# A change to a kernel

A Trainium2 kernel in raw Bass. Each change is traced through the code before it is run; then its result is given, and at the end why.

## The inputs

From the reference program:

~~~python
D_MODEL = 1024
BATCH = 1
SEQ = 256
DEPTH = 2
D_MIX = D_MODEL
SSD_WIDTH = D_MIX // 2
SSD_HEAD_DIM = 64
SSD_HEADS = SSD_WIDTH // SSD_HEAD_DIM
SSD_GROUPS = 2
SSD_STATE = 64
SSD_CONV = 4
SSD_CONV_DIM = SSD_WIDTH + 2 * SSD_GROUPS * SSD_STATE
SSD_CHUNK = 128
DT_MIN = 0.001
DT_MAX = 0.1
HGRN_WIDTH = D_MIX // 4
HGRN_HEAD_DIM = 64
HGRN_HEADS = HGRN_WIDTH // HGRN_HEAD_DIM
HGRN_CHUNK = 16
GATE_FLOOR = 1e-30
RET_WIDTH = D_MIX // 4
RET_HEAD_DIM = 64
RET_HEADS = RET_WIDTH // RET_HEAD_DIM
RET_CHUNK = 128
ROPE_BASE = 10000.0
IN_WIDTHS = (SSD_WIDTH, SSD_CONV_DIM, SSD_HEADS,
             HGRN_WIDTH, HGRN_WIDTH, HGRN_WIDTH, HGRN_WIDTH,
             RET_WIDTH, RET_WIDTH, RET_WIDTH, RET_WIDTH)
D_IN = SSD_WIDTH + SSD_CONV_DIM + SSD_HEADS + 4 * HGRN_WIDTH + 4 * RET_WIDTH
N_GROUPS = 4
EXPERTS_PER_GROUP = 8
N_EXPERTS = N_GROUPS * EXPERTS_PER_GROUP
TOP_K = 2
D_EXPERT = D_MODEL // 4
ADA_SCALE = 0.5
EPS = 1e-6
N_MIXERS = 2
N_A = (DEPTH + 1) // 2
def setup_inputs(seed=0):
    out = dict(first_inputs(seed))
    for name, value in second_inputs(seed + 1).items():
        if name != "x":
            out[name + "_2"] = value
    return out
def setup_inputs(seed=0):
    import zlib
    import numpy as np
    out = dict(_drawn_inputs(seed))
    spreads = {}
    factors = {'norm_ffn_g': 2.729,
     'conv_b': 3.522,
     'ssd_norm_g': 4.012,
     'hgrn_lower_bounds': 6.0,
     'hgrn_norm_g': 6.261,
     'b_grp': 5.473,
     'b_exp': 3.978,
     'ffn_conv_b_2': 6.947,
     'rg_conv_b_2': 4.184,
     'rg_ba_2': 51.11,
     'rg_bx_2': 21.554,
     'gla_b_alpha_2': 8.0}
    for name, (base, spread) in spreads.items():
        noise = np.random.default_rng([zlib.crc32(name.encode()), seed]).standard_normal(out[name].shape)
        drawn = base * np.exp(spread * noise) if base else spread * noise
        out[name] = jnp.asarray(drawn.astype(out[name].dtype))
    for name, factor in factors.items():
        out[name] = (out[name] * factor).astype(out[name].dtype)
    return out
~~~

## The kernel

This version passes the check below. Parts that the changes do not touch are left out, as marked.

~~~python
from contextlib import ExitStack
import numpy as np
import concourse.bass as bass
from concourse import mybir
F32 = mybir.dt.float32
U32 = mybir.dt.uint32
ALU = mybir.AluOpType
ACT = mybir.ActivationFunctionType
AX = mybir.AxisListType
P = 128
D = 1024
T = 256
KT = D // P
DEPTH = 2
EPS = 1e-6
SSD_HEADS, SSD_GROUPS, SSD_CONV = 8, 2, 4
HEAD = 64
HG_HEADS = RET_HEADS = 4
N_GROUPS, PER_GROUP = 4, 8
# ... lines 20 to 25 stand in the diff
D_FF = ((8 * D // 3 + 127) // 128) * 128
FT = D_FF // P
FFN_CONV = 3
TRI = T + P
LEVELS = [1, 2, 4, 8, 16, 32, 64]
BIG = 1e30
GROUP_SLOTS = 128
N_SLOTS = N_GROUPS * GROUP_SLOTS
COLS = {
    "c": 8, "c_2": 8, "final_g": 8, "zero": 1, "one": 1, "eps": 1,
    "norm_mix_g": 8 * DEPTH, "norm_ffn_g": 8 * DEPTH, "b_ada": 48 * DEPTH, "b_ada_2": 48 * DEPTH,
    "norm_g_2": 8 * 4 * DEPTH,
    "conv_w": 6 * SSD_CONV * DEPTH, "conv_b": 6 * DEPTH, "ssd_d": 4 * DEPTH, "ssd_norm_g": 4 * DEPTH,
    "dt_bias": DEPTH, "a_log": DEPTH, "hgrn_lb": 2 * DEPTH, "hgrn_norm_g": 2 * DEPTH,
    "b_route": 36 * DEPTH, "w_route": KT * 36 * DEPTH,
    "ffn_conv_w": 2 * FT * FFN_CONV * DEPTH, "ffn_conv_b": 2 * FT * DEPTH,
    "rg_conv_w": KT * RG_CONV, "rg_conv_b": KT, "rg_ba": KT, "rg_bx": KT, "rg_lambda": KT,
# ... lines 43 to 54 left out
def chunk_sizes():
    out = {}
    for l in range(DEPTH):
# ... lines 58 to 63 left out
        out.update({("ffn_up", l, i): 4096 for i in range(FT // 2)})
        out.update({("ffn_down", l, i): FT * P for i in range(KT)})
    out.update({("rg_in", 0, i): 4096 for i in range(4)})
    out.update({("rg_gates", 0, 0): 4096})
    out.update({("rg_out", 0, i): 4096 for i in range(2)})
    out.update({("gla_in", 0, i): 4096 for i in range(6)})
    out.update({("gla_out", 0, i): 4096 for i in range(2)})
    return out
class Engine:
# ... lines 73 to 75 left out
    def last(self):
        return (self.sem, self.count)
    def do(self, emit, *after):
        waits = [a for a in after if a is not None] + self.held
        self.held = []
        if self.in_order:
            waits.append(self.last())
        self.count += 1
        self.steps.append(([w for w in waits if w[1] > 0], emit))
        return (self.sem, self.count)
    def pad_to(self, count):
        assert count >= self.count, (count, self.count)
        if count > self.count:
            sem, now = self.sem, self.count
            self.steps.append(([(sem, now)], ("pad", count - now)))
# ... lines 91 to 109 left out
    def wait(self, eng, waits, passed):
        for sem, value in waits:
# ... lines 112 to 117 left out
            else:
                passed.append((sem, value))
def two_stacks_kernel(nc, weights, table, x_in, out):
    with ExitStack() as ctx:
# ... lines 122 to 134 left out
        rstd = sb("rstd", T)
        rstd_tmp = sb("rstd_tmp", T)
# ... lines 137 to 139 left out
        banks = [ctx.enter_context(nc.psum_tensor(f"bank{i}", [P, 512], F32)) for i in range(8)]
# ... lines 141 to 143 left out
        PE = Engine(sem("s_tensor"), False)
        V = Engine(sem("s_vector"), True)
        S = Engine(sem("s_scalar"), True)
        G = Engine(sem("s_gpsimd"), True)
        TABLE, X_IN = (s_table, 16), (s_x, 16)
        def col(name, i=0, n=1, parts=P):
            o = OFFSET[name] + i
            return tab[0:parts, o:o + n]
        def join():
            ends = [e.last() for e in (PE, V, S, G)]
            for e in (PE, V, S, G):
                e.held = e.held + ends
# ... lines 156 to 168 left out
        def tt(e, o, a, b, op, *after):
            return e.do(lambda g: g.tensor_tensor(o, a, b, op), *after)
        def ts(e, o, a, s1, s2, op0, op1, *after):
            if s2 is None:
                return e.do(lambda g: g.tensor_scalar(o, a, s1, None, op0), *after)
            return e.do(lambda g: g.tensor_scalar(o, a, s1, s2, op0, op1), *after)
        def stt(o, a, s, b, op0, op1, *after):
            return V.do(lambda g: g.scalar_tensor_tensor(out=o, in0=a, scalar=s, in1=b, op0=op0, op1=op1), *after)
        def recip(o, a, *after):
            return V.do(lambda g: g.reciprocal(o, a), *after)
        def act(o, a, func, *after, scale=1.0, bias=None):
            b = bias if bias is not None else 0.0
            if bias is None and func != ACT.Copy:
                b = col("zero", parts=a.shape[0])
                if a.shape[0] != P:
                    pass
            return S.do(lambda g: g.activation(o, a, func, bias=b, scale=scale), *after)
        def copy(e, o, a, *after):
            if e is S:
                return S.do(lambda g: g.activation(o, a, ACT.Copy, bias=0.0, scale=1.0), *after)
            return e.do(lambda g: g.tensor_copy(o, a), *after)
# ... lines 190 to 211 left out
        def weight(name, l, i):
            k = taken[0]
            if k == len(order):
                place_chunk((name, l, i))
            assert order[k] == (name, l, i), (order[k], name, l, i)
            taken[0] += 1
            start, n, _ = where[k]
            return ring[:, start:start + n], (s_ring[k % RING_UNITS], 16 * (k // RING_UNITS + 1)), k
        class Banks:
            def __init__(self, ids):
                self.ids, self.n, self.free = ids, 0, {i: None for i in ids}
            def take(self):
                i = self.ids[self.n % len(self.ids)]
                self.n += 1
                return i, banks[i], self.free[i]
# ... lines 227 to 229 left out
        def features(*args, **kw):
            run(feature_steps(*args, **kw))
        def tokens(*args, **kw):
            run(token_steps(*args, **kw))
        def chunk_features(name, l, i, *args, **kw):
            yield from feature_steps(*(args[0:1] + weight(name, l, i) + args[1:]), **kw)
        def chunk_tokens(name, l, i, *args, **kw):
            yield from token_steps(*(args[0:1] + weight(name, l, i) + args[1:]), **kw)
        def feature_steps(rot, w, landed, chunk, ncols, rhs, nk, evacuate, ready=None):
# ... lines 239 to 241 left out
            for m0 in range(0, tiles, 2):
                i, bank, free = rot.take()
                ms = [m for m in (m0, m0 + 1) if m < tiles]
                def emit(g, ms=ms, bank=bank):
                    for m in ms:
                        width = min(P, ncols - m * P)
                        for k in range(nk):
                            ins = g.matmul(bank[0:width, (m - ms[0]) * T:(m - ms[0] + 1) * T],
                                           wv[:, k, m * P:m * P + width], rhs[:, k, :],
                                           start=(k == 0), stop=(k == nk - 1))
                    return ins
                done = PE.do(emit, landed, free, ready)
                if m0 + 2 >= tiles:
                    consumed_step(chunk, done)
                rot.free[i] = evacuate(m0, bank[:, 0:len(ms) * T].rearrange("p (a t) -> p a t", t=T), done)
                yield
        def token_steps(rot, w, landed, chunk, rhs, evacuate, ready=None):
            wv = w.rearrange("p (k n) -> p k n", k=KT)
            for b in range(2):
                i, bank, free = rot.take()
                def emit(g, b=b, bank=bank):
                    for k in range(KT):
                        ins = g.matmul(bank[:, :], rhs[:, k, b * P:(b + 1) * P], wv[:, k, :],
                                       start=(k == 0), stop=(k == KT - 1))
                    return ins
                done = PE.do(emit, landed, free, ready)
                if b == 1:
                    consumed_step(chunk, done)
                rot.free[i] = evacuate(b, bank[:, :], done)
                yield
        def inverse_rms(src, tiles, ones, sq, bank, width, *after):
            for k in tiles:
                if k % 2:
                    q = act(sq[:, k, :], src[:, k, :], ACT.Square, *after)
                else:
# ... lines 277 to 284 stand in the diff
        def modulated_norm(mod, gain, shift_at, scale_at):
            join()
            a = Arena()
            sq = a.take(KT, T)
            gain1 = small[:, 0:8]
            g1 = stt(gain1, mod[:, scale_at:scale_at + 8], col("one"), gain, ALU.add, ALU.mult)
            r = inverse_rms(x, list(range(KT)), ones, sq, banks[0], D)
            for k in range(KT):
                m = stt(h[:, k, :], x[:, k, :], gain1[:, k:k + 1], rstd[:, :], ALU.mult, ALU.mult, r)
                last = act(h[:, k, :], h[:, k, :], ACT.Identity, m, bias=mod[:, shift_at + k:shift_at + k + 1])
            return last
        class Modulations:
# ... lines 297 to 301 left out
            def step(self):
                if self.begun == len(self.chunks):
                    return
                name, l, i, c_at, bias = self.chunks[self.begun]
                self.add_bias()
                w, landed, chunk = weight(name, l, i)
                wv = w.rearrange("p (k n) -> p k n", k=KT)
                p = self.begun % 2
                acc = ada_acc[:, 512 * p:512 * p + 512]
                for k in range(KT):
                    c_k = c_act[:, c_at + k:c_at + k + 1]
                    if k == 0:
                        done = ts(V, acc, wv[:, k, :], c_k, None, ALU.mult, None, landed, self.acc_free[p])
                    else:
                        done = stt(acc, wv[:, k, :], c_k, acc, ALU.mult, ALU.add)
                consumed_step(chunk, done)
                self.sum_rows()
                self.scaled = (acc, p, 4 * self.begun, bias, done)
                self.begun += 1
            def sum_rows(self):
                if self.scaled is not None:
                    acc, p, dst, bias, done = self.scaled
                    bank = self.bank
                    def emit(g):
                        for m in range(4):
                            ins = g.matmul(bank[:, m:m + 1], acc[:, m * P:(m + 1) * P], col("one"),
# ... lines 328 to 330 left out
                    self.summed = (bank, dst, bias, self.acc_free[p])
                    self.scaled = None
            def add_bias(self):
                if self.summed is not None:
                    bank, dst, bias, done = self.summed
                    self.bank_free = tt(V, mods[:, dst:dst + 4], bank[:, 0:4], bias, ALU.add, done)
                    self.summed = None
            def through(self, layer, chunks):
                while self.begun < 12 * layer + chunks:
                    self.step()
# ... lines 341 to 350 left out
        class Background:
            def __init__(self, *steps):
                self.steps = list(steps)
            def step(self, n=1):
                while n and self.steps:
                    try:
                        next(self.steps[0])
                        n -= 1
                    except StopIteration:
                        self.steps.pop(0)
            def finish(self):
                while self.steps:
                    self.step()
# ... lines 364 to 368 left out
        def leveled_scores(q, k, cum, heads, nt, a, rot, beside, *after):
            scores = a.take(4, TRI)
# ... lines 371 to 379 left out
            def products(lhs, rhs, off_diagonal, *wait):
                out = []
                for members, blocks in groups:
# ... lines 383 to 398 left out
                    for at_, b in enumerate(blocks):
                        width = len(members) * P
                        out.append((members, b, i, bank[:, at_ * width:(at_ + 1) * width], done))
                return out
            def place(blocks, mask):
                for members, b, i, data, done in blocks:
                    m0, step, count = members[0], (members[1] - members[0]), len(members)
                    cols = P if mask is None else b * T
                    dst = scores[:, m0:m0 + step * (count - 1) + 1:step, cols:cols + P]
                    data = data.rearrange("p (n t) -> p n t", t=P)
                    if mask is None:
                        rot.free[i] = copy(V, dst, data, done)
# ... lines 411 to 415 left out
            def views(n):
                seg = dict(n=nt * T // (2 * halves[n]), t=2 * halves[n])
                flat = [v.rearrange("p n t -> p (n t)").rearrange("p (n t) -> p n t", **seg) for v in (cum, q, k)]
                return flat + [expo2[:, n % 2, :].rearrange("p (n t) -> p n t", **seg),
                               both2[:, n % 2, :].rearrange("p (n t) -> p n t", **seg)]
            def exponents(n):
# ... lines 422 to 424 left out
                tt(V, ev[:, :, 0:half], mid, cv[:, :, 0:half], ALU.subtract, *after)
                d = tt(V, ev[:, :, half:], cv[:, :, half:], mid, ALU.subtract)
                return act(expo2[:, n % 2, :], expo2[:, n % 2, :], ACT.Exp, d)
# ... lines 428 to 435 left out
            for n in range(len(halves)):
# ... lines 437 to 442 left out
                read[n % 2] = PE.last()
                e = e_next
                beside()
            place(waiting, mask)
            return scores, V.last()
        def head_norm_gate(src_bank, dst, gain, ones_m, width, gate, sq, o, sum_bank, tiles, *after):
            for n in tiles:
                s = copy(S, o[:, n, :], src_bank[:, n, :], *after)
            for n in tiles:
# ... lines 452 to 461 stand in the diff
                           for i in range(12)])
        ada.bank = banks[2]
        def ada_until(layer):
            if ada.begun < 12 * layer:
                ada.step()
        def token_mixer(l, mod, h_ready):
            join()
            a = Arena()
            mixed = a.take(KT, T)
            conv = a.take(6, T)
            silu_z, sig_hg, silu_rg = a.take(4, T), a.take(2, T), a.take(2, T)
            v_tok, xs_tok = a.take(2, 512), a.take(2, 512)
            hq, hk, cum_f = a.take(2, T), a.take(2, T), a.take(2, T)
            rq, rk = a.take(2, T), a.take(2, T)
            dt_u, dt_e, dt, cum = a.take(T), a.take(T), a.take(T), a.take(T)
            log_f, ones_row = a.take(2, T), a.take(T)
            V.do(lambda g: g.memset(ones_row, 1.0))
            rot, pair = Banks([0, 1]), Banks([6, 7])
            def convolve(base):
                def evacuate(m0, bank, done):
# ... lines 482 to 488 stand in the diff
                            f = stt(conv[:, m, d:], bank[:, j, 0:T - d], w(tap), conv[:, m, d:],
                                    ALU.mult, ALU.add, f)
                    act(conv[:, base + m0:base + m0 + 2, :], conv[:, base + m0:base + m0 + 2, :], ACT.Silu, f)
                    return f
                return evacuate
            neg_a = lower[0:8, 4 * DEPTH:4 * DEPTH + 1]
            conv_bc = convolve(4)
            def bc_dt(m0, bank, done):
                if m0 == 0:
                    return conv_bc(0, bank, done)
                act(neg_a, col("a_log", l, parts=8), ACT.Exp)
                u = ts(V, dt_u[0:8, :], bank[0:8, 0, :], col("dt_bias", l, parts=8), None, ALU.add, None, done)
                z = stt(dt_e[0:8, :], dt_u[0:8, :], -1.0, dt_u[0:8, :], ALU.mult, ALU.max, S.last())
                act(dt_e[0:8, :], dt_e[0:8, :], ACT.Exp, z, scale=-1.0)
                z = act(dt_e[0:8, :], dt_e[0:8, :], ACT.Ln, bias=col("one", parts=8))
                stt(dt[0:8, :], dt_u[0:8, :], 0.0, dt_e[0:8, :], ALU.max, ALU.add, z)
                ts(V, dt_e[0:8, :], dt[0:8, :], neg_a, -1.0, ALU.mult, ALU.mult)
                V.do(lambda g: g.tensor_tensor_scan(cum[0:8, :], ones_row[0:8, :], dt_e[0:8, :], 0.0,
                                                    ALU.mult, ALU.add))
                return u
            def hf_hq(m0, bank, done):
                if m0 == 2:
                    return copy(S, hq[:, :, :], bank, done)
                f = act(hk[:, :, :], bank, ACT.Sigmoid, done)
                for j in range(2):
                    ts(V, hk[:, j, :], hk[:, j, :], lower[:, 4 + 2 * l + j:5 + 2 * l + j],
                       lower[:, 2 * l + j:2 * l + j + 1], ALU.mult, ALU.add, f)
                g_ = ts(V, log_f[:, :, :], hk[:, :, :], GATE_FLOOR, None, ALU.max, None)
                ts(V, hk[:, :, :], hk[:, :, :], -1.0, 1.0, ALU.mult, ALU.add)
                g_ = act(log_f[:, :, :], log_f[:, :, :], ACT.Ln, g_, scale=LN_SHIFT)
                ts(V, log_f[:, :, :], log_f[:, :, :], -float(np.log(LN_SHIFT)), None, ALU.add, None, g_)
                for j in range(2):
                    V.do(lambda g, j=j: g.tensor_tensor_scan(cum_f[:, j, :], ones_row, log_f[:, j, :], 0.0,
                                                             ALU.mult, ALU.add))
                return f
            run(chunk_features("in", l, 1, rot, 264, h, KT, bc_dt, h_ready))
# ... lines 525 to 538 stand in the diff
            cols8 = a.take(4, 8)
            sq, o = a.take(4, T), a.take(4, T)
            conv_ready = [S.last(), V.last()]
            def turn_cols(g):
                for n, (src, b) in enumerate(((cum, 0), (cum, 1), (dt, 0), (dt, 1))):
                    ins = g.matmul(banks[3][:, n * 8:(n + 1) * 8], src[0:8, b * P:(b + 1) * P], ident[0:8, 0:8],
                                   start=True, stop=True)
                return ins
            turned = PE.do(turn_cols, *conv_ready)
            copy(V, cols8[:, :, :].rearrange("p a b -> p (a b)"), banks[3][:, 0:32], turned)
            beside.step()
            for grp in range(2):
                r = slice(64 * grp, 64 * grp + 64)
                i, bank, free = pair.take()
                def emit(g, r=r, bank=bank):
                    g.matmul(bank[:, 0:T], conv[r, 4, 0:P], conv[r, 5, :], start=True, stop=True)
                    return g.matmul(bank[:, T:TRI], conv[r, 4, P:T], conv[r, 5, P:T], start=True, stop=True)
                done = PE.do(emit, free, *conv_ready)
                pair.free[i] = copy(V, score[:, grp, :], bank[:, 0:TRI], done)
            def xs_turn(b):
                i, bank, free = pair.take()
                def emit(g):
                    for m in range(4):
                        ins = g.transpose(bank[:, m * P:(m + 1) * P], conv[:, m, b * P:(b + 1) * P], ident)
                    return ins
                turned = PE.do(emit, free)
                pair.free[i] = copy(S, xs_tok[:, b, :], bank[:, :], turned)
            xs_turn(0)
            xs_turn(1)
            xs_ready = S.last()
            beside.step()
# ... lines 570 to 572 left out
            def spread_cum(n):
                if n < SSD_HEADS:
                    i, bank, free = pair.take()
                    spread[n] = (i, bank, PE.do(lambda g: g.matmul(
                        bank[:, 0:T], ident[0:8, n:n + 1].broadcast_to([8, P]), cum[0:8, :],
                        start=True, stop=True), free))
            def decay(n):
                i, bank, done = spread.pop(n)
                s2 = n % 2
                stt(dec[:, s2, 0:T], bank[:, 0:T], cols8[:, 0, n:n + 1], neg_mask[:, 0:T],
                    ALU.subtract, ALU.add, done)
                pair.free[i] = stt(dec[:, s2, T:TRI], bank[:, P:T], cols8[:, 1, n:n + 1], neg_mask[:, T:TRI],
                                   ALU.subtract, ALU.add)
                return act(dec[:, s2, :], dec[:, s2, :], ACT.Exp, pair.free[i])
# ... lines 587 to 589 left out
            for n in range(SSD_HEADS):
# ... lines 591 to 593 left out
                stt(gmat[:, s2, 0:T], score[:, grp, 0:T], cols8[:, 2, n:n + 1], dec[:, s2, 0:T],
                    ALU.mult, ALU.mult, e, g_free[s2])
                d = stt(gmat[:, s2, T:TRI], score[:, grp, T:TRI], cols8[:, 3, n:n + 1], dec[:, s2, T:TRI],
                        ALU.mult, ALU.mult)
                rows = slice(64 * (n % 2), 64 * (n % 2) + 64)
                beside.step()
                g_free[s2] = weighted_values(banks[4 + n // 4], rows, (n // 2 % 2) * T,
                                             [xs_tok[:, b, n * HEAD:(n + 1) * HEAD] for b in range(2)],
                                             gmat[:, s2, :], d, xs_ready)
                if n % 2:
# ... lines 604 to 609 stand in the diff
                out_read = tt(V, o[:, m, :], o[:, m, :], silu_z[:, m, :], ALU.mult, S.last())
            beside.step()
            for grp in range(2):
                r = inverse_rms(o, [2 * grp, 2 * grp + 1], ones, sq, banks[3], 256, V.last(), S.last())
                for m in (2 * grp, 2 * grp + 1):
# ... lines 615 to 620 stand in the diff
                                          pair, lambda: ada_until(1))
            for n in range(HG_HEADS):
                rows = slice(64 * (n % 2), 64 * (n % 2) + 64)
                last = weighted_values(banks[4], rows, (n // 2) * T,
                                       [v_tok[:, b, n * HEAD:(n + 1) * HEAD] for b in range(2)],
                                       scores[:, n, :], done, out_read)
            sq, o = a.take(2, T), a.take(2, T)
            head_norm_gate(banks[4][:, :].rearrange("p (a t) -> p a t", t=T), lambda n: mixed[:, 4 + n, :],
                           lambda n: col("hgrn_norm_g", 2 * l + n), ones_head, HEAD, sig_hg, sq, o, banks[3],
                           (0, 1), last)
            join()
            a.at = mark
# ... lines 633 to 635 left out
            for r_ in (rq, rk):
                tt(V, ra[:, :, :], r_[:, :, :], cos, ALU.mult)
                tt(V, rb[:, :, :], r_[:, :, :], sin, ALU.mult)
                tt(V, r_[:, 0, :], ra[:, 0, :], rb[:, 1, :], ALU.subtract)
                ready = tt(V, r_[:, 1, :], rb[:, 0, :], ra[:, 1, :], ALU.add)
            rs = a.take(4, TRI)
            for n in range(RET_HEADS):
                r = slice(32 * n, 32 * n + 32)
                i, bank, free = pair.take()
# ... lines 645 to 653 left out
                pair.free[i] = d = tt(V, rs[:, n, :], bank[:, 0:TRI], col("ret_decay", n * TRI, TRI), ALU.mult, done)
                rows = slice(64 * (n % 2), 64 * (n % 2) + 64)
                last = weighted_values(banks[5], rows, (n // 2) * T,
                                       [v_tok[:, b, 256 + n * HEAD:256 + (n + 1) * HEAD] for b in range(2)],
                                       rs[:, n, :], d, out_read)
            sq, o = a.take(2, T), a.take(2, T)
            head_norm_gate(banks[5][:, :].rearrange("p (a t) -> p a t", t=T), lambda n: mixed[:, 6 + n, :],
                           lambda n: col("one"), ones_head, HEAD, silu_rg, sq, o, banks[3], (0, 1), last)
            ada.through(l, 6)
            ready = V.last()
            for c in range(2):
                def add(m0, bank, done, c=c):
                    for j in range(2):
                        m = 4 * c + m0 + j
                        r = stt(x[:, m, :], bank[:, j, :], mod[:, 16 + m:17 + m], x[:, m, :],
                                ALU.mult, ALU.add, done)
                    return r
                run(chunk_features("out", l, c, rot, 512, mixed, KT, add, ready))
        def moe(l, mod):
            join()
# ... lines 674 to 686 left out
            bias = col("b_route", l * 36, 36).unsqueeze(1).broadcast_to([P, 2, 36])
# ... lines 688 to 739 left out
            base = a.at
            def gathered_experts():
# ... lines 742 to 793 left out
                for e in range(N_EXPERTS + 1):
                    if e < N_EXPERTS:
                        p, grp = e % 2, e // PER_GROUP
                        w, landed, chunk = weight("gate_up", l, e)
# ... lines 798 to 821 left out
                    if e > 0:
                        j = e - 1
                        q, grp, yb = j % 2, j // PER_GROUP, 0
                        w, landed, chunk = weight("down", l, j)
# ... lines 826 to 850 left out
            def dense_experts():
# ... lines 852 to 876 left out
                for e in range(N_EXPERTS + 1):
                    if e < N_EXPERTS:
                        p = e % 2
                        gate, up = banks[4], banks[5]
                        w, landed, chunk = weight("gate_up", l, e)
# ... lines 882 to 901 left out
                    if e > 0:
                        q = (e - 1) % 2
                        w, landed, chunk = weight("down", l, e - 1)
# ... lines 905 to 921 left out
            def beside_expert(e):
                V.pad_to(v_start + V_PRELUDE + V_STEPS * e)
                if ada.begun < ada_end and e % 2 == 1:
                    ada.step()
            first_chunk, starts = taken[0], [(e, e.count, e.steps, e.held) for e in (PE, V, S)]
            paths = []
            for path in (gathered_experts, dense_experts):
# ... lines 929 to 934 left out
                paths.append([(e.count, e.steps) for e, _, _, _ in starts])
            for n, (e, _, before_branch, held) in enumerate(starts):
# ... lines 937 to 941 left out
                e.steps.append(([flagged] + held, ("branch", overflow[0:1, 0:1], paths[1][n][1], paths[0][n][1])))
            ada.bank, ada.acc_free, ada.bank_free = banks[2], [None, None], None
            join()
            for m in range(KT):
                stt(x[:, m, :], banks[m // 2][:, (m % 2) * T:(m % 2 + 1) * T], mod[:, 40 + m:41 + m], x[:, m, :],
                    ALU.mult, ALU.add, PE.last())
        def gated_residual(mod, y, gain, gate_at, sq):
            col2 = small[:, 8:16]
            tt(V, col2, mod[:, gate_at:gate_at + 8], gain, ALU.mult)
            r = inverse_rms(y, list(range(KT)), ones, sq, banks[7], D, V.last(), S.last())
            for k in range(KT):
                stt(y[:, k, :], y[:, k, :], col2[:, k:k + 1], rstd[:, :], ALU.mult, ALU.mult, r)
                tt(V, x[:, k, :], x[:, k, :], y[:, k, :], ALU.add)
        def project_out(name, src, y):
            rot = Banks([0, 1, 2, 3])
            for c in range(2):
                w, landed, chunk = weight(name, 0, c)
                features(rot, w, landed, chunk, 512, src, KT,
                         lambda m0, bank, done, c=c: copy(S, y[:, 4 * c + m0:4 * c + m0 + 2, :], bank, done))
        def rglru(l, h_ready):
            join()
            a = Arena()
            xc, gate = a.take(KT, T), a.take(KT, T)
            r_, i_, decay, mult = a.take(KT, T), a.take(KT, T), a.take(KT, T), a.take(KT, T)
            sp = small[:, 16:32]
            rot = Banks([0, 1, 2, 3])
            lam = col("rg_lambda", 0, KT)
            d = stt(sp[:, 0:8], lam, -1.0, lam, ALU.mult, ALU.max)
            act(sp[:, 0:8], sp[:, 0:8], ACT.Exp, d, scale=-1.0)
            d = act(sp[:, 0:8], sp[:, 0:8], ACT.Ln, bias=col("one"))
            ts(V, sp[:, 8:16], lam, -1.0, 0.0, ALU.mult, ALU.max, d)
            tt(V, sp[:, 8:16], sp[:, 8:16], sp[:, 0:8], ALU.add)
            ts(V, sp[:, 0:8], sp[:, 8:16], -RG_C, None, ALU.mult, None)
            ts(V, sp[:, 8:16], sp[:, 8:16], RG_C, None, ALU.mult, None)
            def convolve(m0, bank, done, c):
# ... lines 977 to 983 stand in the diff
                        f = stt(xc[:, m, s:], bank[:, j, 0:T - s], w(tap), xc[:, m, s:], ALU.mult, ALU.add, f)
                return f
            for c in range(2):
                w, landed, chunk = weight("rg_in", 0, 2 + c)
                features(rot, w, landed, chunk, 512, h, KT,
# ... lines 989 to 999 stand in the diff
                    i, bank, free = rot.take()
                    def emit(g, which=which, b=b, bank=bank):
                        for m in range(2):
                            for k in range(2):
                                ins = g.matmul(bank[:, m * T:(m + 1) * T], gv[:, which, b, k, m * P:(m + 1) * P],
                                               xc[:, 2 * b + k, :], start=(k == 0), stop=(k == 1))
                        return ins
                    done = PE.do(emit, g_landed, conv_done, free)
                    for m in range(2):
# ... lines 1009 to 1028 stand in the diff
        def gla(l, h_ready):
            join()
            a = Arena()
            q, k, cum = a.take(4, T), a.take(4, T), a.take(4, T)
            v_tok, silu_r = a.take(2, D), a.take(KT, T)
            z = a.take(T)
            lgt = a.take(4, T)
            ones_row = a.take(T)
            rot = Banks([0, 1, 2, 3])
# ... lines 1038 to 1045 left out
            d = copy(V, z[0:GLA_RANK, :], banks[4][0:GLA_RANK, 0:T], done)
# ... lines 1047 to 1053 left out
            for m in range(4):
                d = ts(V, lgt[:, m, :], banks[5 + m // 2][:, (m % 2) * T:(m % 2 + 1) * T],
                       col("gla_b_alpha", m), None, ALU.add, None, done)
            ab = a.take(4, T)
            d = stt(ab[:, :, :], lgt[:, :, :], -1.0, lgt[:, :, :], ALU.mult, ALU.max)
            act(ab[:, :, :], ab[:, :, :], ACT.Exp, d, scale=-1.0)
            d = act(ab[:, :, :], ab[:, :, :], ACT.Ln, bias=col("one"))
            stt(lgt[:, :, :], lgt[:, :, :], 0.0, ab[:, :, :], ALU.min, ALU.subtract, d)
            ts(V, lgt[:, :, :], lgt[:, :, :], 1.0 / GLA_TAU, None, ALU.mult, None)
            for m in range(4):
                V.do(lambda g, m=m: g.tensor_tensor_scan(cum[:, m, :], ones_row, lgt[:, m, :], 0.0,
                                                         ALU.mult, ALU.add))
            w, landed, chunk = weight("gla_in", 0, 1)
            features(rot, w, landed, chunk, 512, h, KT,
                     lambda m0, bank, done: copy(S, k[:, m0:m0 + 2, :], bank, done))
            w, landed, chunk = weight("gla_in", 0, 0)
# ... lines 1070 to 1095 stand in the diff
            for n in range(GLA_HEADS):
                r = inverse_rms(o, [2 * n, 2 * n + 1], ones, sq, banks[4], GLA_DV, V.last(), S.last())
                for j in range(2):
                    m = 2 * n + j
                    stt(o[:, m, :], o[:, m, :], col("gla_norm_g", j), rstd[:, :], ALU.mult, ALU.mult, r)
                    tt(V, o[:, m, :], o[:, m, :], silu_r[:, m, :], ALU.mult)
            join()
            y = arena[:, 0:2048].rearrange("p (a b) -> p a b", b=T)
            project_out("gla_out", o, y)
            return y, sq
        def conv_ffn(l, h_ready):
            join()
            a = Arena()
# ... lines 1109 to 1133 stand in the diff
            ready = V.last()
            for m in range(KT):
                w, landed, chunk = weight("ffn_down", l, m)
                features(rot, w, landed, chunk, P, act_t, FT,
                         lambda m0, bank, done, m=m: copy(S, y[:, m:m + 1, :], bank, done), ready)
            return y, sq
        for which, name in ((0, "c"), (1, "c_2")):
            act(c_act[:, 8 * which:8 * which + 8], col(name, 0, 8), ACT.Silu, TABLE)
        lb, tmp4 = col("hgrn_lb", 0, 4), lower[:, 8:16]
        tt(V, tmp4[:, 0:2], lb[:, 0:2], lb[:, 2:4], ALU.max, TABLE)
        tt(V, lower[:, 0:2], lb[:, 0:2], tmp4[:, 0:2], ALU.subtract)
        d = tt(V, lower[:, 2:4], lb[:, 2:4], tmp4[:, 0:2], ALU.subtract)
        d = act(lower[:, 0:4], lower[:, 0:4], ACT.Exp, d)
        tt(V, tmp4[:, 0:2], lower[:, 0:2], lower[:, 2:4], ALU.add, d)
        recip(tmp4[:, 2:4], tmp4[:, 0:2])
        tt(V, lower[:, 0:2], lower[:, 0:2], tmp4[:, 2:4], ALU.mult)
        tt(V, lower[:, 2:4], lower[:, 2:4], tmp4[:, 2:4], ALU.mult)
        tt(V, lower[:, 2:4], lower[:, 0:2], lower[:, 2:4], ALU.add)
        tt(V, lower[:, 2:4], lower[:, 2:4], lower[:, 0:2], ALU.subtract)
        tt(V, lower[:, 0:2], lower[:, 0:2], lower[:, 0:2], ALU.subtract)
        ts(V, lower[:, 4:8], lower[:, 0:4], -1.0, 1.0, ALU.mult, ALU.add)
        for e in (PE, V, S):
# ... lines 1156 to 1164 left out
        join()
        sq = Arena().take(KT, T)
        r = inverse_rms(x, list(range(KT)), ones, sq, banks[0], D)
        for k in range(KT):
            stt(x[:, k, :], x[:, k, :], col("final_g", k), rstd[:, :], ALU.mult, ALU.mult, r)
        for l in range(DEPTH):
# ... lines 1171 to 1174 left out
            join()
# ... lines 1176 to 1178 left out
            join()
            gated_residual(mod, y, col("norm_g_2", (4 * l + 3) * 8, 8), 40, sq)
        finished = V.last()
# ... lines 1182 to 1209 left out
def kernel(**inputs):
# ... lines 1211 to 1230 left out
    one = np.ones((P, 1))
# ... lines 1232 to 1258 left out
    for name, width in COLS.items():
# ... lines 1260 to 1314 left out
~~~

## The check

Each version is built for the chip and then run in the instruction-level simulator with its race detector on. The run must end, and the outputs must be finite and agree with the reference within bounds. A version can fail by a data race, a semaphore race, a deadlock, NaN or inf, wrong values, a read of memory that it has not written, or a refusal by the build. The simulator fills memory that was never written with NaN and refuses most reads of bytes that still belong to an earlier tile. The race detector takes semaphore waits and drains, with what follows from them, as order. Queue order serves between TensorE's matmuls and transposes, except in the row-tile case below; on another engine it does not order a compute instruction's write after an earlier compute instruction's read, whatever the distance. It also counts as data races, when nothing orders them, two engines on one PSUM bank and 32-partition quadrant, reads included; two matmuls from different row tiles of one tiling mode into one bank and quadrant; and two Pool instructions in which different Q7 cores both read or both write the same 16 partitions, the cores being counted from each operand's start partition. A wait on an engine's compute instruction covers its earlier compute instructions. Most reads of SBUF or PSUM bytes last written under another tensor's name are refused, padding included.

## Change 1, to the kernel above

~~~diff
--- before.py
+++ after.py
@@ -20,6 +20,7 @@
 N_EXPERTS = N_GROUPS * PER_GROUP
 FE = D // 4
 GATE_FLOOR = 1e-30
+TANH_FLOOR = 1e-19
 LN_SHIFT = 2.0 ** 40
 RG_BLOCKS, RG_CONV, RG_C = 4, 4, 8.0
 GLA_HEADS, GLA_DK, GLA_DV, GLA_RANK, GLA_TAU = 4, 128, 256, 16, 16.0
@@ -277,8 +278,8 @@
                     q = tt(V, sq[:, k, :], src[:, k, :], src[:, k, :], ALU.mult, *after)
                 done = PE.do(lambda g, k=k: g.matmul(bank[:, 0:T], ones, sq[:, k, :], start=(k == tiles[0]),
                                                      stop=(k == tiles[-1])), q, *after)
-            root = act(rstd_tmp[:, :], bank[:, 0:T], ACT.Sqrt, done, V.last(), scale=1.0 / width, bias=col("eps"))
-            return recip(rstd[:, :], rstd_tmp[:, :], root)
+            act(rstd_tmp[:, :], bank[:, 0:T], ACT.Ln, done, V.last(), scale=1.0 / width, bias=col("eps"))
+            return act(rstd[:, :], rstd_tmp[:, :], ACT.Exp, scale=-0.5)
         ones = col("ones", 0, P)
         ones_head = col("ones_head", 0, P)
         ident = col("ident", 0, P)
@@ -452,10 +453,9 @@
                 tt(V, sq[:, n, :], o[:, n, :], o[:, n, :], ALU.mult, s)
                 done = PE.do(lambda g, n=n: g.matmul(sum_bank[:, 0:T], ones_m, sq[:, n, :], start=True, stop=True),
                              V.last(), S.last())
-                root = act(rstd_tmp[:, :], sum_bank[:, 0:T], ACT.Sqrt, done, V.last(), scale=1.0 / width,
-                           bias=col("eps"))
-                r = recip(rstd[:, :], rstd_tmp[:, :], root)
-                stt(o[:, n, :], o[:, n, :], gain(n), rstd[:, :], ALU.mult, ALU.mult)
+                act(rstd_tmp[:, :], sum_bank[:, 0:T], ACT.Ln, done, V.last(), scale=1.0 / width, bias=col("eps"))
+                r = act(rstd[:, :], rstd_tmp[:, :], ACT.Exp, scale=-0.5)
+                stt(o[:, n, :], o[:, n, :], gain(n), rstd[:, :], ALU.mult, ALU.mult, r)
                 tt(V, dst(n), o[:, n, :], gate[:, n, :], ALU.mult)
         ada = Modulations([(name, l, i, 8 * which, col(("b_ada", "b_ada_2")[which], 48 * l + 4 * i, 4))
                            for name, l, which in (("ada", 0, 0), ("ada", 1, 0), ("ada_2", 0, 1), ("ada_2", 1, 1))
@@ -482,7 +482,7 @@
                     for j in range(2):
                         m = base + m0 + j
                         w = lambda tap: col("conv_w", (l * SSD_CONV + tap) * 6 + m)
-                        f = act(conv[:, m, :], bank[:, j, :], ACT.Identity, done, V.last(), scale=w(3),
+                        f = act(conv[:, m, :], bank[:, j, :], ACT.Identity, done, scale=w(3),
                                 bias=col("conv_b", l * 6 + m))
                         for tap in (2, 1, 0):
                             d = 3 - tap
@@ -525,14 +525,13 @@
             run(chunk_features("in", l, 0, rot, 512, h, KT, convolve(0)))
             beside = Background(
                 chunk_features("in", l, 5, rot, 512, h, KT,
-                               lambda m0, bank, done: act(silu_z[:, m0:m0 + 2, :], bank, ACT.Silu, done)),
+                               lambda m0, bank, done: copy(S, silu_z[:, m0:m0 + 2, :], bank, done)),
                 chunk_features("in", l, 2, rot, 512, h, KT, hf_hq),
                 chunk_tokens("in", l, 3, rot, h, lambda b, bank, done: copy(S, v_tok[:, b, :], bank, done)),
                 chunk_features("in", l, 4, rot, 512, h, KT,
                                lambda m0, bank, done: copy(S, (rq, rk)[m0 // 2][:, :, :], bank, done)),
                 chunk_features("in", l, 6, rot, 512, h, KT,
-                               lambda m0, bank, done: act((sig_hg, silu_rg)[m0 // 2][:, :, :], bank,
-                                                          (ACT.Sigmoid, ACT.Silu)[m0 // 2], done)))
+                               lambda m0, bank, done: copy(S, (sig_hg, silu_rg)[m0 // 2][:, :, :], bank, done)))
             mark = a.at
             score = a.take(2, TRI)
             dec, gmat = a.take(2, TRI), a.take(2, TRI)
@@ -604,6 +603,7 @@
                     ada_until(1)
                 e = e_next
             done = PE.last()
+            act(silu_z[:, :, :], silu_z[:, :, :], ACT.Silu)
             for m in range(4):
                 stt(o[:, m, :], conv[:, m, :], col("ssd_d", 4 * l + m),
                     banks[4 + m // 2][:, (m % 2) * T:(m % 2 + 1) * T], ALU.mult, ALU.add, done)
@@ -615,6 +615,8 @@
                     stt(mixed[:, m, :], o[:, m, :], col("ssd_norm_g", 4 * l + m), rstd[:, :],
                         ALU.mult, ALU.mult, r)
             beside.finish()
+            act(silu_rg[:, :, :], silu_rg[:, :, :], ACT.Silu)
+            act(sig_hg[:, :, :], sig_hg[:, :, :], ACT.Sigmoid)
             join()
             a.at = mark
             scores, done = leveled_scores(hq, hk, cum_f, [(n // 2, 64 * (n % 2), 64) for n in range(4)], 2, a,
@@ -977,7 +979,7 @@
                 for j in range(2):
                     m = 4 * c + m0 + j
                     w = lambda tap: col("rg_conv_w", tap * KT + m)
-                    f = act(xc[:, m, :], bank[:, j, :], ACT.Identity, done, V.last(), scale=w(3),
+                    f = act(xc[:, m, :], bank[:, j, :], ACT.Identity, done, scale=w(3),
                             bias=col("rg_conv_b", m))
                     for tap in (2, 1, 0):
                         s = 3 - tap
@@ -989,11 +991,6 @@
                          lambda m0, bank, done, c=c: convolve(m0, bank, done, c), h_ready)
             conv_done = V.last()
             gw, g_landed, g_chunk = weight("rg_gates", 0, 0)
-            for c in range(2):
-                w, landed, chunk = weight("rg_in", 0, c)
-                features(rot, w, landed, chunk, 512, h, KT,
-                         lambda m0, bank, done, c=c: act(gate[:, 4 * c + m0:4 * c + m0 + 2, :], bank,
-                                                         ACT.Gelu_apprx_tanh, done))
             gv = gw.rearrange("p (w b k n) -> p w b k n", w=2, b=RG_BLOCKS, k=2)
             for which, (dst, bias) in enumerate(((r_, "rg_ba"), (i_, "rg_bx"))):
                 for b in range(RG_BLOCKS):
@@ -1009,20 +1006,27 @@
                         rot.free[i] = act(dst[:, 2 * b + m, :], bank[:, m * T:(m + 1) * T], ACT.Sigmoid, done,
                                           bias=col(bias, 2 * b + m))
             consumed[g_chunk] = PE.last()
+            gates = Background(*[chunk_features(
+                "rg_in", 0, c, rot, 512, h, KT,
+                lambda m0, bank, done, c=c: copy(S, gate[:, 4 * c + m0:4 * c + m0 + 2, :], bank, done))
+                for c in range(2)])
+            gates.step(2)
             for m in range(KT):
                 act(decay[:, m, :], r_[:, m, :], ACT.Exp, scale=sp[:, m:m + 1])
                 e = act(mult[:, m, :], r_[:, m, :], ACT.Tanh, scale=sp[:, 8 + m:9 + m])
-            ts(V, r_[:, :, :], mult[:, :, :], 1.0, None, ALU.add, None, e)
-            recip(r_[:, :, :], r_[:, :, :])
-            stt(mult[:, :, :], mult[:, :, :], 2.0, r_[:, :, :], ALU.mult, ALU.mult)
-            d = ts(V, mult[:, :, :], mult[:, :, :], GATE_FLOOR, None, ALU.max, None)
-            e = act(mult[:, :, :], mult[:, :, :], ACT.Sqrt, d)
             tt(V, i_[:, :, :], i_[:, :, :], xc[:, :, :], ALU.mult)
+            gates.finish()
+            d = ts(V, r_[:, :, :], mult[:, :, :], 2.0, TANH_FLOOR, ALU.mult, ALU.max, e)
+            act(mult[:, :, :], mult[:, :, :], ACT.Ln, bias=col("one"))
+            e = act(r_[:, :, :], r_[:, :, :], ACT.Ln, d)
+            d = tt(V, mult[:, :, :], r_[:, :, :], mult[:, :, :], ALU.subtract, e)
+            e = act(mult[:, :, :], mult[:, :, :], ACT.Exp, d, scale=0.5)
+            act(gate[:, :, :], gate[:, :, :], ACT.Gelu_apprx_tanh)
             tt(V, i_[:, :, :], i_[:, :, :], mult[:, :, :], ALU.mult, e)
             for m in range(KT):
                 V.do(lambda g, m=m: g.tensor_tensor_scan(r_[:, m, :], decay[:, m, :], i_[:, m, :], 0.0,
                                                          ALU.mult, ALU.add))
-            tt(V, xc[:, :, :], gate[:, :, :], r_[:, :, :], ALU.mult)
+            tt(V, xc[:, :, :], gate[:, :, :], r_[:, :, :], ALU.mult, S.last())
             join()
             project_out("rg_out", xc, decay)
             return decay, mult
@@ -1070,26 +1074,28 @@
             features(rot, w, landed, chunk, 512, h, KT,
                      lambda m0, bank, done: S.do(lambda g: g.activation(
                          q[:, m0:m0 + 2, :], bank, ACT.Copy, bias=0.0, scale=GLA_DK ** -0.5), done))
-            for c in range(2):
-                w, landed, chunk = weight("gla_in", 0, 2 + c)
-                tokens(rot, w, landed, chunk, h,
-                       lambda b, bank, done, c=c: copy(S, v_tok[:, b, 512 * c:512 * (c + 1)], bank, done))
-            for c in range(2):
-                w, landed, chunk = weight("gla_in", 0, 4 + c)
-                features(rot, w, landed, chunk, 512, h, KT,
-                         lambda m0, bank, done, c=c: act(silu_r[:, 4 * c + m0:4 * c + m0 + 2, :], bank,
-                                                         ACT.Silu, done))
-            join()
-            a.at = a.at - 1024 - T - 1024 - T
-            scores, done = leveled_scores(q, k, cum, [(n, 0, P) for n in range(4)], 4, a, Banks([6, 7]),
-                                          lambda: None)
+            beside = Background(*[chunk_tokens(
+                "gla_in", 0, 2 + c, rot, h,
+                lambda b, bank, done, c=c: copy(S, v_tok[:, b, 512 * c:512 * (c + 1)], bank, done))
+                for c in range(2)], *[chunk_features(
+                    "gla_in", 0, 4 + c, rot, 512, h, KT,
+                    lambda m0, bank, done, c=c: copy(S, silu_r[:, 4 * c + m0:4 * c + m0 + 2, :], bank, done))
+                    for c in range(2)])
+            pair = Banks([6, 7])
+            pair.free[6] = V.last()
+            qk_ready = S.last()
+            scores, done = leveled_scores(q, k, cum, [(n, 0, P) for n in range(4)], 4, a, pair,
+                                          beside.step, qk_ready)
+            beside.finish()
+            act(silu_r[:, :, :], silu_r[:, :, :], ACT.Silu)
             o = h
+            out_free = [S.last(), PE.last()]
             for n in range(GLA_HEADS):
                 for j in range(2):
                     m = 2 * n + j
                     last = weighted_values(banks[m // 2], slice(0, P), j * T,
                                            [v_tok[:, b, m * P:(m + 1) * P] for b in range(2)],
-                                           scores[:, n, :], done)
+                                           scores[:, n, :], done, *out_free)
                 copy(S, o[:, 2 * n:2 * n + 2, :], banks[n][:, :].rearrange("p (a t) -> p a t", t=T), last)
             join()
             sq = v_tok.rearrange("p a b -> p (a b)").rearrange("p (a b) -> p a b", b=T)
@@ -1109,25 +1115,31 @@
             y, sq = a.take(KT, T), a.take(KT, T)
             act_t = a.take(FT, T)
             tmp = a.take(2, 4, T)
-            rot = Banks([0, 1, 3, 4])
-            rot2 = [0, None, None]
+            rot = Banks([0, 1, 3, 4, 5, 6, 7])
+            buf_free = [None, None]
             for c in range(FT // 2):
                 w, landed, chunk = weight("ffn_up", l, c)
                 buf = tmp[:, c % 2, :, :]
                 def convolve(m0, bank, done, c=c, buf=buf):
+                    firsts = []
                     for j in range(2):
                         m = (0 if m0 == 0 else FT) + 2 * c + j
-                        w = lambda tap: col("ffn_conv_w", (l * FFN_CONV + tap) * 2 * FT + m)
+                        firsts.append(act(buf[:, m0 + j, :], bank[:, j, :], ACT.Identity, done, buf_free[c % 2],
+                                          scale=col("ffn_conv_w", (l * FFN_CONV + 2) * 2 * FT + m),
+                                          bias=col("ffn_conv_b", l * 2 * FT + m)))
+                    for j in range(2):
+                        m = (0 if m0 == 0 else FT) + 2 * c + j
                         d = buf[:, m0 + j, :]
-                        f = act(d, bank[:, j, :], ACT.Identity, done, V.last(), scale=w(2),
-                                bias=col("ffn_conv_b", l * 2 * FT + m))
                         for tap in (1, 0):
                             s = 2 - tap
-                            f = stt(d[:, s:], bank[:, j, 0:T - s], w(tap), d[:, s:], ALU.mult, ALU.add, f)
+                            f = stt(d[:, s:], bank[:, j, 0:T - s],
+                                    col("ffn_conv_w", (l * FFN_CONV + tap) * 2 * FT + m), d[:, s:],
+                                    ALU.mult, ALU.add, firsts[1])
                     if m0 == 0:
                         act(buf[:, 0:2, :], buf[:, 0:2, :], ACT.Gelu_apprx_tanh, f)
                     else:
-                        tt(V, act_t[:, 2 * c:2 * c + 2, :], buf[:, 0:2, :], buf[:, 2:4, :], ALU.mult, S.last())
+                        buf_free[c % 2] = tt(V, act_t[:, 2 * c:2 * c + 2, :], buf[:, 0:2, :], buf[:, 2:4, :],
+                                             ALU.mult, S.last())
                     return f
                 features(rot, w, landed, chunk, 512, h, KT, convolve, h_ready)
                 ada.step()
~~~

### Trace

1. Hunks in order.
   - `TANH_FLOOR = 1e-19` is a new constant.
   - `inverse_rms` and `head_norm_gate` replace Sqrt plus reciprocal by Ln and Exp. `rstd` is now written by S.
   - The token mixer's `convolve` drops `V.last()` from the Identity activation that reads the `rot` bank and writes `conv[:, m, :]`.
   - Background chunks 5 and 6 now evacuate by plain copy. Silu and Sigmoid run in place later on `silu_z`, `silu_rg` and `sig_hg`.
   - The rglru `convolve` drops `V.last()` in the same way, on `xc`.
   - The rglru gate chunks move into a Background. The sqrt becomes Ln and Exp, and Gelu runs late.
   - gla turns its value and gate chunks into a Background beside `leveled_scores`. It drops a join and an `a.at` rewind.
   - `conv_ffn` uses seven banks and `buf_free`, and does both Identity activations before the taps.

2. `inverse_rms`: is `rstd` overwritten while V still reads it? The Ln takes `done, V.last()`, so every earlier V reader of `rstd` is covered, and S is in order behind it (`Engine(sem("s_scalar"), True)` adds its own last). The returned value is the Exp. The printed callers pass `r` to their first `stt`, and later V instructions follow in order. `rstd_tmp` is now used by S only. The Ln argument is mean square plus eps, which is positive. The bank is reused by the next group's matmul behind `V.last(), S.last()`, and that covers the Ln's read.

3. `head_norm_gate`: `stt(o..., rstd, ..., r)` waits on the Exp. The next trip's matmul into `sum_bank` waits on `S.last()`, and its Ln waits on `V.last()`, which is past the previous `stt`. These lines close it.

4. Token mixer `convolve`. The lines after the change are `f = act(conv[:, m, :], bank[:, j, :], ACT.Identity, done, scale=w(3), ...)` followed by `f = stt(conv[:, m, d:], bank[:, j, 0:T - d], w(tap), conv[:, m, d:], ..., f)` for taps 2, 1, 0, inside `for j in range(2)`.
   - As data, `conv[:, m, :]` has a distinct m on each trip. The arena's older users are behind `join()`, so no overwrite hazard arises there.
   - The remaining question is the PSUM bank. `feature_steps` hands over `bank[:, 0:len(ms) * T]` viewed as (a t). With T = 256 fp32, j = 0 is bytes 0 to 1023 and j = 1 is bytes 1024 to 2047, so both lie in one 2 KiB bank over the same 128 partitions.

5. First call by hand: layer 0, `run(chunk_features("in", l, 1, ...))`, m0 = 0. `bc_dt` sends it to `conv_bc(0, bank, done)`, with `rot` bank 0.
   - S, j = 0: waits on `done` (PE) and on its own last; reads bank 0 columns 0 to 255; writes conv 4. Call its count s1.
   - V, j = 0: tap 2 waits on s1 and reads bank 0 columns 0 to 254. Taps 1 and 0 follow in order.
   - S, j = 1: waits on `done` and s1 only, and reads bank 0 columns 256 to 511.
   
   What orders S at j = 1 against V's three taps at j = 0? `e.held`, filled by `join()`, was consumed by the first instruction after it. `in_order` adds only the engine's own semaphore. The removed `V.last()` was the single wait that put the j = 0 taps before this read. The taps wait on s1, not on the later activation, so neither direction has an edge. S can begin j = 1 exactly when V begins tap 2.

6. Is a read against a read harmless? The Trainium skill's PSUM page says a ScalarE read with a VectorE read on one bank and quadrant raises the collision error, at disjoint columns as well. The check likewise counts two engines on one bank and quadrant as a race, reads included. The pair in step 5 is therefore a race, and `convolve(0)` repeats it for later pairs.
   - Between pairs there is no such overlap: the next m0 takes the other bank of `Banks([0, 1])`, and a bank's reuse waits on `rot.free[i]`, the last V tap.

7. rglru `convolve` has the same shape: activation for j, then `f = stt(xc[:, m, s:], bank[:, j, 0:T - s], ...)`, with j = 1's activation waiting on `done` and S only. The same conflict arises on banks 0 to 3, later in the run.

8. `conv_ffn`: does it share the fault? Both activations go first, `firsts.append(act(...))`, and each tap waits on `firsts[1]`, so V starts only after S has finished with that bank.
   - For the buffer, chunk c = 2 reuses `tmp[:, 0]` and waits on `buf_free[0]`, the product of c = 0. The last chunk, c = 21, waits on c = 19's.
   - The new banks 5, 6 and 7 avoid `ada.bank` 2. `gated_residual` later writes bank 7 behind `V.last(), S.last()`.

9. Late Silu. `silu_z` is finished by chunk 5's two steps, and the steps in front of the head loop alone number two. The in-place Silu follows the copies on S, and `out_read` waits on `S.last()`. `silu_rg` and `sig_hg` come after `beside.finish()` and before a `join()`. All are ordered.

10. rglru tail: `r_` is overwritten by `ts(..., e)` with e the last Tanh, so S's reads of `r_` are over. The Ln on `mult` is after that `ts` read? The first Ln, `act(mult, mult, ACT.Ln, bias=col("one"))`, carries no wait on d, while the V instruction d reads `mult[:, :, :]`. S would thus overwrite `mult` while V reads it. Nothing in the call names d; the second Ln does. This is a second unordered pair: a write after a read on another engine, in SBUF. The tail's later `tt` waits on the second Ln and does not help.

11. gla: `pair.free[6] = V.last()` covers V's earlier reads of bank 6, and `qk_ready` goes to the scores. Banks 0 to 3 are rewritten behind `out_free`. The scores now sit above `ab`, 10 T more of arena per partition; the arena's size is in left-out lines, so no total can be formed.

12. Weighing: the conflict in step 5 comes in layer 0's first mixer projection, before the rglru faults of steps 7 and 10. No wait closes it on any schedule, and the race detector goes by order rather than timing. The forecast is a data race reported on a `rot` bank between a ScalarE read and VectorE tap reads.

Verdict before the run: it fails with a data race (chance of passing: 3 in 100).

### Result

The version failed with a data race.

~~~text
PsumBankConflict: PSUM bank conflict (core 0): DVE READ(bank0) and the earlier Activation READ(bank0) both use PSUM bank 0, partitions 0-31, and nothing orders them: the earlier instruction is Activation instruction #19 and engine DVE is only synchronized with Activation instructions through #18.
Prior Instruction I-13709 : ACT Activation wait:S[s_scalar]>=18 out=[dt.float32@arena_set+3328:[[17408, 128], [1, 256]]] in=[dt.float32@bank0_set+256:[[512, 128], [1, 256]], dt.float32@parameter_table_set+368:[[6481, 128], [1, 1]], dt.float32@parameter_table_set+338:[[6481, 128], [1, 1]], 0] func=ActivationFunctionType.Identity  update:S[s_scalar]++1
Current Instruction I-9113 : DVE TensorScalarPtr wait:S[s_vector]>=61 out=[dt.float32@arena_set+3073:[[17408, 128], [1, 255]]] in=[dt.float32@bank0_set:[[512, 128], [1, 255]], dt.float32@parameter_table_set+331:[[6481, 128], [1, 1]], dt.float32@arena_set+3073:[[17408, 128], [1, 255]]] op0=AluOpType.mult reverse0=False op1=AluOpType.add reverse1=False apply_transpose=False is_tensor_scalar_addr=False is_scalar_tensor_tensor=True is_tensor_tensor_scan=False negate_second_output=False  update:S[s_vector]++1
~~~

## Trying a fix

Step 5 found it: Activation #19 is the `j = 1` Identity (bank0 offset 256); the DVE tap (arena 3073, conv 4) has waited only through #18. Both activations must precede the taps, as in `conv_ffn`; step 7's twin, step 10's Ln and the unwaited `i_` product need mending too.

~~~diff
--- before.py
+++ after.py
@@ -485,4 +485,7 @@
                         f = act(conv[:, m, :], bank[:, j, :], ACT.Identity, done, scale=w(3),
                                 bias=col("conv_b", l * 6 + m))
+                    for j in range(2):
+                        m = base + m0 + j
+                        w = lambda tap: col("conv_w", (l * SSD_CONV + tap) * 6 + m)
                         for tap in (2, 1, 0):
                             d = 3 - tap
@@ -982,4 +985,7 @@
                     f = act(xc[:, m, :], bank[:, j, :], ACT.Identity, done, scale=w(3),
                             bias=col("rg_conv_b", m))
+                for j in range(2):
+                    m = 4 * c + m0 + j
+                    w = lambda tap: col("rg_conv_w", tap * KT + m)
                     for tap in (2, 1, 0):
                         s = 3 - tap
@@ -1015,8 +1021,8 @@
                 act(decay[:, m, :], r_[:, m, :], ACT.Exp, scale=sp[:, m:m + 1])
                 e = act(mult[:, m, :], r_[:, m, :], ACT.Tanh, scale=sp[:, 8 + m:9 + m])
-            tt(V, i_[:, :, :], i_[:, :, :], xc[:, :, :], ALU.mult)
+            tt(V, i_[:, :, :], i_[:, :, :], xc[:, :, :], ALU.mult, e)
             gates.finish()
             d = ts(V, r_[:, :, :], mult[:, :, :], 2.0, TANH_FLOOR, ALU.mult, ALU.max, e)
-            act(mult[:, :, :], mult[:, :, :], ACT.Ln, bias=col("one"))
+            act(mult[:, :, :], mult[:, :, :], ACT.Ln, d, bias=col("one"))
             e = act(r_[:, :, :], r_[:, :, :], ACT.Ln, d)
             d = tt(V, mult[:, :, :], r_[:, :, :], mult[:, :, :], ALU.subtract, e)
~~~

In both `convolve` functions the first tap now waits on the second activation, so neither bank half is read by two engines. Waiting on `e`, the last Tanh, puts the `i_` product behind all Sigmoids; `d` holds the Ln until `mult` is read. No instruction or storage is added. The waits point backwards, so no cycle arises. The left-out lines of `leveled_scores`, now without a join in `gla`, are the main remaining risk. Chance of passing: 83 in 100.

The patched version passed the check.

The run confirms that the version passes, not each of the four edits alone; it was not run on a chip. The patch cures the fault and keeps `V.last()` out. "Both activations must precede the taps" is too strong: restoring `V.last()` would also order the reads. "So neither bank half is read by two engines" is false as worded: both engines still read each half, but VectorE starts on the bank only after ScalarE has finished both of its reads. The `i_` product waits for the last Tanh, though the Sigmoids would suffice.

## Why change 1 failed

The deciding rule is in the check's text and in the Trainium skill's PSUM page: two engines on one bank and quadrant conflict where nothing orders them, reads included. That page measured ScalarE and VectorE reads raising `PSUM_COLLISION` even at disjoint columns, and states that colliding readers mostly get wrong data. A chip can return wrong data where the two reads overlap in time.

Before the change, `V.last()` in the Identity activation put every j = 0 tap before the j = 1 read.

The trace in hindsight. Step 5 decided it; its s1 is #18.

One sentence of step 8 is false: "The last chunk, c = 21, waits on c = 19's". FT is 22 and the loop is `range(FT // 2)`, so the last c is 10 and waits on c = 8's.

Step 10's second fault is sound by the code (not run alone): the Ln overwrites `mult` with no wait on d. The patched version gives that Ln the wait.

The trace missed a further fault: `tt(V, i_[:, :, :], i_[:, :, :], xc[:, :, :], ALU.mult)` reads ScalarE's Sigmoid output with no wait (not run alone); the patched version adds `e`.

Step 9's count of two steps rests on printed lines only, because lines 570 to 572 and 587 to 589 before the head loop's body are left out. Step 11's 10 T follows from the removed rewind, and it rightly formed no total.

To carry over. When a wait is dropped from an instruction that reads or writes a PSUM bank, check that every access of another engine to the same bank and quadrant is still ordered against it. Reads by two engines at disjoint columns of one bank and quadrant still need an order.
